# A change to a kernel

A Trainium2 kernel in Tile. Each change is traced through the code before it is run; then its result is given, and at the end why.

## The inputs

From the reference program:

~~~python
D_MODEL = 2048
BATCH = 1
SEQ = 256
DEPTH = 1
S5_WIDTH = D_MODEL // 2
S5_GROUP = 16
S5_GROUPS = S5_WIDTH // S5_GROUP
S5_STATE = 64
S5_DT_MIN = 0.001
S5_DT_MAX = 0.1
DN_HEADS = 8
DN_DK = 128
DN_DV = 128
DN_QK_WIDTH = DN_HEADS * DN_DK
DN_V_WIDTH = DN_HEADS * DN_DV
DN_CONV = 4
DN_CHUNK = 64
DN_DT_MIN = 0.001
DN_DT_MAX = 0.1
FFN_DIM = 5632
FFN_CONV = 3
NORM_EPS = 1e-6
OFF_U = S5_WIDTH
OFF_QKV = OFF_U + 2 * DN_QK_WIDTH + DN_V_WIDTH
OFF_Z = OFF_QKV + DN_V_WIDTH
OFF_BETA = OFF_Z + DN_HEADS
OFF_ALPHA = OFF_BETA + DN_HEADS
OFF_GS = OFF_ALPHA + D_MODEL
N_IN = OFF_GS + D_MODEL
SPLITS = [OFF_U, OFF_QKV, OFF_Z, OFF_BETA, OFF_ALPHA, OFF_GS]
HEAD_DIM_A = 64
HQ_A = 16
HKV_A = 4
GQA_GROUP = HQ_A // HKV_A
WINDOW = 128
ROPE_THETA = 10000.0
H_B = 4
DK_B = D_MODEL // 2 // H_B
DV_B = D_MODEL // H_B
GK_RANK = 16
GK_NORMALIZER = 16.0
CHUNK = 64
D_FF = ((8 * D_MODEL // 3 + 255) // 256) * 256
CONV_WIDTH = 3
EPS = 1e-6
Q_A = HQ_A * HEAD_DIM_A
QK_B = H_B * DK_B
def setup_inputs(seed=0):
    out = dict(first_inputs(seed))
    for name, value in second_inputs(seed + 1).items():
        if name != "x":
            out[name + "_2"] = value
    return out
def setup_inputs(seed=0):
    import zlib
    import numpy as np
    out = dict(_drawn_inputs(seed))
    spreads = {}
    factors = {'mix_norm_w': 3.919,
     's5_log_dt': 35.352,
     's5_a_re': 64.0,
     's5_a_im': 35.064,
     's5_b_re': 48.536,
     's5_b_im': 50.488,
     's5_c_re': 49.088,
     's5_c_im': 49.408,
     'dn_norm_w': 7.907,
     'ffn_norm_w': 3.538,
     'mix_norm_pre_2': 5.133,
     'mix_norm_post_2': 8.0,
     'attn_sinks_2': 64.0,
     'b_gk_2': 4.35,
     'gla_norm_2': 8.0,
     'ffn_norm_pre_2': 21.259,
     'ffn_norm_post_2': 34.486,
     'conv_b_2': 21.312}
    for name, (base, spread) in spreads.items():
        noise = np.random.default_rng([zlib.crc32(name.encode()), seed]).standard_normal(out[name].shape)
        drawn = base * np.exp(spread * noise) if base else spread * noise
        out[name] = jnp.asarray(drawn.astype(out[name].dtype))
    for name, factor in factors.items():
        out[name] = (out[name] * factor).astype(out[name].dtype)
    return out
~~~

## The kernel

This version passes the check below. Parts that the changes do not touch are left out, as marked.

~~~python
import numpy as np
import concourse.bass as bass
import concourse.tile as tile
from concourse import mybir
F32 = mybir.dt.float32
F32R = mybir.dt.float32r
I32 = mybir.dt.int32
A = mybir.AluOpType
AF = mybir.ActivationFunctionType
PSUM = bass.MemoryType.PSUM
DRAM = bass.MemoryType.DRAM
P = 128
L = 256
DM = 2048
KT = DM // P
EPS = 1e-6
NEG = -1.0e30
MAGIC = 12582912.0
PI2 = float(np.float32(6.2831849))
HALF_FF = 22
class Job:
    def __init__(self, name, kt, groups, form="F", k0=0):
        self.name, self.kt, self.groups, self.form, self.k0 = name, kt, groups, form, k0
def _pair(base, n):
    return [[base + 2 * i, base + 2 * i + 1] for i in range(n // 2)]
WIDE = [[4 * i + n for n in range(4)] for i in range(3)] + [[12, 13], [14, 15]]
# ... lines 27 to 58 left out
SOURCE = {
# ... lines 60 to 72 left out
JOB_SRC = {j: s for s, js in SOURCE.items() for j in js}
def chunk_list(job):
    out = []
    for gi, g in enumerate(job.groups):
        step = 16 // len(g)
        for k in range(0, job.kt, step):
            out.append((gi, k, min(step, job.kt - k)))
    return out
def pack_offsets():
    off, sizes = {}, {}
    for j in job_list():
        src = JOB_SRC[j.name]
        at = sizes.get(src, 0)
        for gi, k, nk in chunk_list(j):
            off[j.name, gi, k] = at
            at += P * nk * P * len(j.groups[gi])
        sizes[src] = at
    return off, sizes
QA_HEADS = [0, 4, 1, 5, 2, 6, 3, 7, 8, 12, 9, 13, 10, 14, 11, 15]
def tile_columns(src, w):
    if src == "w_in":
        pad = np.zeros((w.shape[0], P), w.dtype)
        pad[:, 0:8] = w[:, 5120:5128]
        pad[:, 32:40] = w[:, 5128:5136]
        return [w[:, :1024], pad, w[:, 1024:5120], w[:, 5136:]]
    if src == "w_in_2":
        pad = np.zeros((w.shape[0], P), w.dtype)
        pad[:, :16] = w[:, 5632:5648]
        qa = w[:, :1024].reshape(-1, 16, 64)[:, QA_HEADS].reshape(-1, 1024)
        return [qa, w[:, 1024:5632], pad, w[:, 5648:]]
    return [w]
def pack_weights(src, w):
    off, sizes = pack_offsets()
    w = np.ascontiguousarray(w[0])
# ... lines 107 to 109 left out
    tiles = []
# ... lines 111 to 124 left out
def cols(v):
    return np.ascontiguousarray(v.reshape(-1, P).T)
def taps(w):
    k, c = w.shape
    return w.reshape(k, c // P, P).transpose(2, 1, 0).reshape(P, -1)
def rows8(v):
    out = np.zeros((P, 1), v.dtype)
    out[:8, 0] = v
    return out
PV = [
# ... lines 135 to 138 left out
PV_OFF = {}
# ... lines 140 to 143 left out
PV_N = _n
def s5_state(v):
    return np.ascontiguousarray(v.reshape(32, P).T)
def s5_blocks(v):
    out = np.zeros((2, 64, 32, 2, 16), v.dtype)
    v = v.reshape(32, 2, 64, 16)
    for e in range(2):
        out[e, :, :, e, :] = v[:, e].transpose(1, 0, 2)
    return out.reshape(P, 1024)
def constants():
    i = np.arange(P)
    c = {}
    c["ident"] = np.eye(P, dtype=np.float32)
    c["ones"] = np.ones((P, P), np.float32)
    z = np.zeros((P, 16), np.float32)
    z[:, 7] = 1
    c["pick"] = z
    c0 = np.concatenate([c["ident"], c["ones"], z], 1)
    tri = np.where(i[:, None] <= i[None, :], 0.0, NEG)
    a = [tri, np.zeros((P, P))]
    for n in (16, 32, 64):
        bi, bj = i[:, None] // n, i[None, :] // n
        a.append(-((bi == bj + 1) & (bi % 2 == 1)).astype(np.float32))
    a.append(np.broadcast_to(2 * np.arange(P), (P, P)))
    a.append((i[:, None] // 16 == i[None, :] // 16).astype(np.float32))
    ca = np.concatenate(a, 1).astype(np.float32)
    q, kk = i[:, None], i[None, :]
    m = [np.where(kk > q, 0.0, NEG), np.where(kk <= q, 0.0, NEG)]
    m.append(((q // 64 == kk // 64) & (q <= kk)).astype(np.float32))
    m.append(np.broadcast_to((np.arange(L) % 64 != 0), (P, L)))
    sw = np.zeros((P, P))
    for d in range(P):
        if d % 64 < 32:
            sw[d + 32, d] = -1
        else:
            sw[d - 32, d] = 1
    m.append(sw)
    inv = np.float32(10000.0) ** (-np.arange(0, 64, 2, dtype=np.float32) / np.float32(64))
    m.append(inv[i % 32][:, None])
    cb = np.concatenate(m, 1).astype(np.float32)
    return c0, ca, cb
C0_N = 272
CA_N = 768
CB_N = 769
def pieces(v, n):
    out = []
    for _ in range(n):
        m, e = np.frexp(v)
        p = float(np.ldexp(np.trunc(m * 4096), e - 12))
        out.append(p)
        v -= p
    return out, float(v)
class StopBuild(Exception):
    pass
class Kern:
    def __init__(self, tc, ap, taps=None, stop=None):
        self.tc, self.ap, self.nc = tc, ap, tc.nc
        self.taps, self.stop = taps or {}, stop
        self.V, self.S, self.G, self.T = self.nc.vector, self.nc.scalar, self.nc.gpsimd, self.nc.tensor
        self.off, _ = pack_offsets()
        self.jobs = {j.name: j for j in job_list()}
        self.bg = []
        self.rate = {}
        self.fg = []
        self.forced = {}
    def tt(self, out, a, b, op, eng=None):
        (eng or self.V).tensor_tensor(out=out, in0=a, in1=b, op=op)
    def ts(self, out, a, s1, op0, s2=None, op1=None, eng=None):
        kw = {} if op1 is None else dict(op1=op1)
        (eng or self.V).tensor_scalar(out=out, in0=a, scalar1=s1, scalar2=s2, op0=op0, **kw)
    def stt(self, out, a, s, b, op0, op1):
        self.V.scalar_tensor_tensor(out=out, in0=a, scalar=s, in1=b, op0=op0, op1=op1)
    def act(self, out, a, f, scale=1.0, bias=0.0, accum=None):
        kw = {} if accum is None else dict(accum_out=accum)
        self.S.activation(out, a, f, bias=bias, scale=scale, **kw)
    def dma(self, out, a):
        self.nc.sync.dma_start(out, a)
    def tap(self, name, t):
        if name in self.taps:
            self.dma(self.taps[name], t)
    def sbt(self, shape, dt=F32, tag=None, bufs=1, name=None):
        return self.sb.tile(shape, dt, tag=tag, bufs=bufs, name=name or tag)
    def bank(self, i):
        return self.banks[i][:]
    def pv(self, name, i=0, n=1):
        o, _ = PV_OFF[name]
        return self.pvt[:, o + i:o + i + n]
    def step(self):
        for lst in (self.fg, self.bg):
            for g in list(lst):
                try:
                    for _ in range(self.rate.get(id(g), 1)):
                        next(g)
                except StopIteration:
                    lst.remove(g)
    def finish(self, g, why):
        n = 0
        while g in self.bg or g in self.fg:
            self.step()
            n += 1
        if n:
            self.forced[why] = n
    def flush(self):
        while self.fg:
            for g in list(self.fg):
                try:
                    next(g)
                except StopIteration:
                    self.fg.remove(g)
    def spawn(self, g, rate=1):
        self.bg.append(g)
        self.rate[id(g)] = rate
        return g
    MOD_EVERY = {"wout": 2, "up1a": 11, "dw1a": 2, "up1b": 11, "dw1b": 2, "qb": 2, "kb": 2, "vb": 2, "og": 2, "ga": 2, "gb": 2, "wba": 2, "wbb": 2, "wout2": 2}
    def plan(self, names):
# ... lines 259 to 277 left out
        self.dma_at = self.split_at = self.part = 0
    def fetch(self, upto, part=None):
        while self.dma_at < min(upto, len(self.chunks)):
            j, gi, k, nk, nf = self.chunks[self.dma_at]
# ... lines 282 to 327 left out
    def run(self, name, rhs, evac, ready=None):
# ... lines 329 to 332 left out
        T = self.T
        cur = None
        while u < len(self.units) and self.chunks[self.units[u][0]][0] is j:
# ... lines 336 to 342 left out
            if k == 0:
                cur = self.pmain.tile([P, 2, 512], F32, tag="main", bufs=2, name="main")
# ... lines 345 to 369 left out
            if k + nk == j.kt:
                self.fg.append(evac(gi, cur))
    def halves(self, ps, nf=2, out=None):
        lo = self.sbt([P, 2, L], F32, "evlo", 1, "evlo")
        out = self.sbt([P, 2, L], F32, "ev", 3, "ev") if out is None else out
        self.S.copy(lo[:, :nf], ps[:, :nf, L:])
        self.tt(out[:, :nf], ps[:, :nf, :L], lo[:, :nf], A.add)
        return out
    def rsqrt(self, y, x, t):
        self.ts(t.bitcast(I32), x.bitcast(I32), 1, A.logical_shift_right)
        self.ts(y.bitcast(I32), t.bitcast(I32), -1.0, A.mult, 1597463007.0, A.add)
        self.ts(x, x, -0.5, A.mult)
        n = x.shape[1]
        for _ in range(3):
            if n <= 2:
                for c in range(n):
                    c = slice(c, c + 1)
                    self.stt(t[:, c], y[:, c], x[:, c], y[:, c], A.mult, A.mult)
            else:
                self.tt(t, y, y, A.mult)
                self.tt(t, t, x, A.mult)
            self.stt(y, t, 1.5, y, A.add, A.mult)
    def roundn(self, out, a, m=MAGIC, eng=None):
        self.ts(out, a, m, A.add, m, A.subtract, eng)
# ... lines 394 to 406 left out
    def turns(self, th, tmp, hi=None):
# ... lines 408 to 432 left out
        else:
            self.roundn(r, acc)
            self.tt(th, acc, r, A.subtract)
    def token_rows(self, bank, col, acc, n=1):
        for h in range(2):
            self.T.matmul(bank[:, col + h:col + h + 1], acc[:, h * P:h * P + P], self.ones[:, 0:1], start=True, stop=True)
    def spread(self, bank, at, r, dg):
        for h in range(2):
            self.ts(dg[:, h], self.ident, r[:, h:h + 1], A.mult)
        for h in range(2):
            self.T.matmul(bank[:, at + h * P:at + h * P + P], self.ones, dg[:, h], start=True, stop=True)
    def build(self, ctx):
        tc, ap = self.tc, self.ap
        self.RAWB, self.HB = 3, 4
        self.sb = ctx.enter_context(tc.tile_pool(name="sb", bufs=1))
        self.pmain = ctx.enter_context(tc.tile_pool(name="pmain", bufs=2, space=PSUM))
        self.pbg = ctx.enter_context(tc.tile_pool(name="pbg", bufs=1, space=PSUM))
        self.banks = [self.pbg.tile([P, 512], F32, name="bank%d" % i) for i in range(4)]
        self.dr = ctx.enter_context(tc.tile_pool(name="dr", bufs=1, space=DRAM))
        names = [j.name for j in job_list()]
        if self.stop:
            names = names[:names.index(self.stop) + 1]
        self.plan(names)
        self.pvt = self.sbt([P, PV_N], F32, "pv")
        c0 = self.c0 = self.sbt([P, C0_N], F32, "c0")
        self.dma(self.pvt[:, 0:16], ap["pv"][:, 0:16])
        self.ident, self.ones, self.pick = c0[:, 0:128], c0[:, 128:256], c0[:, 256:272]
        self.xs = self.sbt([P, KT, 512], F32R, "xs")
        self.R = self.sbt([P, L], F32, "R")
        self.ss = [self.sbt([P, 2, 8], F32, f"ss{i}") for i in range(2)]
        self.sm = self.sbt([P, 16], F32, "sm")
        self.mod = self.sbt([P, 96], F32, "mod")
        try:
# ... lines 466 to 469 left out
    def dram(self, name, shape):
        return self.dr.tile(shape, F32, tag=name, name=name, bufs=1)
    def xrhs(self, k):
        return self.xs[:, k, :]
    def split_scaled(self, k, x, w):
        hi, lo = self.xs[:, k, 0:L], self.xs[:, k, L:]
        self.act(hi, x, AF.Copy, scale=w)
        self.stt(lo, x, w, hi.bitcast(F32), A.mult, A.subtract)
    def split_into(self, dst, x, scale=1.0):
        hi, lo = dst[:, 0:L], dst[:, L:]
        self.act(hi, x, AF.Copy, scale=scale)
        if scale == 1.0:
            self.tt(lo, x, hi.bitcast(F32), A.subtract)
        else:
            self.stt(lo, x, scale, hi.bitcast(F32), A.mult, A.subtract)
    def rsqrt_mean(self, out, sums):
        sm = self.sm
        self.V.tensor_reduce(out=sm[:, 0:2], in_=sums, op=A.add, axis=mybir.AxisListType.X)
        self.ts(sm[:, 0:2], sm[:, 0:2], 1.0 / DM, A.mult, EPS, A.add)
        self.rsqrt(out, sm[:, 0:2], sm[:, 2:4])
    def row_scale(self, r):
        dg = self.sbt([P, 2, P], F32, "dg")
        self.spread(self.bank(2), 0, r, dg)
        self.S.copy(self.R, self.bank(2)[:, 0:L])
    def square_sums(self, x, sums, quick=False):
        n = x.shape[2]
        for h in range(2):
            t = self.tmp[:, 2560 + 512 * h:2560 + 512 * h + n]
            if quick and h:
                self.V.tensor_tensor_reduce(t, x[:, h], x[:, h], 1.0, 0.0, A.mult, A.add, sums[:, h:h + 1])
            else:
                self.act(t, x[:, h], AF.Square, accum=sums[:, h:h + 1])
    def tiles(self, name, g):
        t = self.jobs[name].groups[g]
        return slice(P * t[0], P * t[-1] + P)
    def to_features(self, i, x):
        b = [self.bank(2 * (i % 2) + n)[:, 0:L] for n in range(2)]
        for n in range(2):
            for h in range(2):
                self.T.transpose(b[n][:, P * h:P * h + P], x[:, h, P * n:P * n + P], self.ident)
        return b
    def rbc(self, n):
        return self.R.unsqueeze(1).to_broadcast([P, n, L])
    def block1(self):
        ap, sm = self.ap, self.sm
        V, S, G, T = self.V, self.S, self.G, self.T
        self.big = self.sbt([P, 11264], F32, "big")
        self.X = self.sbt([P, 4096], F32, "X")
        self.ys32 = self.sbt([P, 4096], F32, "ysp")
        self.small = self.sbt([P, 2048], F32, "small")
        self.tmp = self.sbt([P, 3584], F32, "tmp")
# ... lines 521 to 601 left out
        raw = self.halves(ps)
# ... lines 603 to 618 left out
    def ev_ba(self, g, ps):
        raw = self.halves(ps, 1)
        yield
        self.tt(self.ba, raw[:, 0], self.R, A.mult)
    def ev_qkv(self, t, ps):
        raw = self.halves(ps)
# ... lines 625 to 638 left out
    def ev_z(self, g, ps):
        raw = self.halves(ps)
        yield
        self.tt(raw, raw, self.rbc(2), A.mult)
        yield
        self.act(raw, raw, AF.Silu)
        yield
        yield
        self.dma(self.d_z[g], raw)
        self.z_done += 1
    def ev_gate(self, dst, g, ps):
        raw = self.halves(ps)
        yield
        self.tt(raw, raw, self.rbc(2), A.mult)
        yield
        self.act(raw, raw, AF.Tanh, scale=0.5)
        yield
        self.dma(dst[g], raw)
    def ev_glu(self, f, ps):
        gl = self.tmp[:, 3072 + L * (f % 2):3072 + L * (f % 2) + L]
        self.dma(gl, self.d_gs[f // 2][:, L * (f % 2):L * (f % 2) + L])
        raw = self.halves(ps)
        yield
        self.act(raw[:, 1], raw[:, 1], AF.Tanh, scale=0.5)
        yield
        self.stt(raw[:, 0], raw[:, 1], 1.0, raw[:, 0], A.add, A.mult)
        yield
        self.stt(raw[:, 0], gl, 1.0, raw[:, 0], A.add, A.mult)
        yield
        self.dma(self.d_m1[f], raw[:, 0])
    def merge_load(self, g):
        b = 1024 * (g % 2)
        t = self.tmp[:, b:b + 1024].rearrange("p (a k t) -> p a k t", a=2, t=L)
        self.dma(t[:, 0], self.d_gdn[g].rearrange("p (k t) -> p k t", t=L))
        self.dma(t[:, 1], self.d_m1[2 * g:2 * g + 2].rearrange("k p t -> p k t"))
        self.ml = getattr(self, "ml", {})
        self.ml[g] = t
    def ev_dnp(self, g, ps):
        if g < 7:
            self.merge_load(g + 1)
        t = self.ml.pop(g)
        raw = self.halves(ps)
        yield
        self.stt(raw, t[:, 0], 1.0, raw, A.add, A.mult)
        yield
        self.stt(raw, raw, 2.0, t[:, 1], A.mult, A.add)
        yield
        for i in range(2):
            self.split_into(self.xm[:, 2 * g + i], raw[:, i], 0.25)
    def ev_wout(self, g, ps):
        c = self.tiles("wout", g)
        x = self.x[:, :, c]
        self.tt(x, x, ps[:, :, :x.shape[2]], A.add)
        yield
        self.square_sums(x, self.ss[0][:, :, g])
        for i in range(c.start // L, c.stop // L):
            b = self.to_features(i, self.x[:, :, L * i:L * i + L])
            yield
            for n in range(2):
                self.split_scaled(2 * i + n, b[n], self.pv("ffnw", 2 * i + n))
            yield
    def s5_task(self):
        ap, V, S, G, T = self.ap, self.V, self.S, self.G, self.T
        sp = self.small[:, 0:1280].rearrange("p (a n) -> p a n", n=32)
        c = [sp[:, i] for i in range(40)]
        tmp = self.tmp
# ... lines 705 to 726 left out
        e, k, sg, ph, p2, a = c[10:16]
# ... lines 728 to 770 left out
        def b3(x):
            return x.rearrange("p (s n) -> p s n", n=32)
        def wcol(x):
            return x.unsqueeze(2).to_broadcast([P, 32, 32])
        crb, cib, arb, aib = wcol(cr), wcol(ci), wcol(cv), wcol(sv)
        br, bi = b3(braw[:, 0]), b3(braw[:, 1])
        (v0, w0), (v1, w1) = (tuple(x.rearrange("p (s e n) -> p e s n", e=2, n=32)[:, e] for e in range(2)) for x in wide)
        t3 = b3(tmp[:, 2048:3072])
        c0, c1, c2, c3 = (cmat[:, i] for i in range(4))
        self.ts(c1, c1, -1.0, A.mult)
        def cmul(o, o2, x, y, p, q, op, op2):
            self.tt(o, x, p, A.mult)
            self.tt(t3, y, q, A.mult)
            yield
            self.tt(o, o, t3, op)
            yield
            self.tt(o2, y, p, A.mult)
            self.tt(t3, x, q, A.mult)
            yield
            self.tt(o2, o2, t3, op2)
            yield
# ... lines 792 to 833 left out
        for j in range(8):
            while self.u_done <= j // 2:
                yield
            cs, sn = (cs0, sn0) if j % 2 == 0 else (cs1, sn1)
            bt = bts[j // 4]
            u, ue = self.u[:, j], us[j % 2]
            self.dma(ue, bass.AP(self.d_u.tensor, 32768 * j, [[P, P], [16384, 2], [1, P]]))
            yield
            yield
            for hf in range(2):
                for i in range(2):
                    s = slice(64 * i, 64 * i + 64)
                    for ri in range(2):
                        o = self.bank(i)[:, P * ri:P * ri + P]
                        T.matmul(o, bt[s, j % 4, 2 * hf + ri], ue[s, hf], start=True, stop=True)
                yield
                for i in range(2):
                    n = 2 * hf + i
                    pri = self.bank(i)[:, 0:L].rearrange("p (r t) -> p r t", r=2)
                    for o, y in ((t13, cs), (t42, sn)):
                        self.tt(o[:, :, n], pri, y[:, n:n + 1].to_broadcast([P, 2, P]), A.mult)
                yield
            self.tt(t1, t1, t2, A.add)
# ... lines 857 to 891 left out
    def dn_task(self):
        V, S, G, T = self.V, self.S, self.G, self.T
        self.small = self.sbt([P, 2048], F32, "small")
        sm, tmp, big, X = self.small, self.tmp, self.big, self.X
        rows = sm[0:8, 0:768]
        g0, g1, beta = rows[:, 0:L], rows[:, L:384], rows[:, 384:640]
        ax, tr, ea = sm[0:8, 768:1024], sm[0:8, 1024:1280], sm[0:8, 1280:1281]
        rows16 = sm[0:16, 1288:1544]
        tokc = sm[:, 1544:1576].rearrange("p (a h) -> p a h", h=8)
        n32, x32, t32 = (sm[:, 1576 + 32 * i:1608 + 32 * i] for i in range(3))
        tri = self.pc[:, 0:P]
        lvl = [self.pc[:, 256 + P * i:384 + P * i] for i in range(3)]
        diag = self.pc[:, 640:768]
        self.dma(diag, self.ap["ca"][:, CA_N:CA_N + P])
        h3 = lambda t, n: t.rearrange("p (h n) -> p h n", n=n)
        LT = [h3(big[:, 6144:7680], 384), h3(X[:, 0:1536], 384)]
        AT = [h3(big[:, 7680:9216], 384), h3(X[:, 1536:3072], 384)]
        TD = [h3(big[:, 9216:10240], P), h3(big[:, 2048:3072], P)]
        TT = [h3(big[:, 10240:11264], P), h3(big[:, 3072:4096], P)]
        q, k, v = (self.qkv[:, 8 * i:8 * i + 8] for i in range(3))
        d_row = self.dram("d_row", [8, 1280])
        d_lt = self.dram("d_lt", [P, 2048])
        d_t = self.dram("d_t", [P, L])
        d_tt = self.dram("d_tt", [P, L])
        def pick(h):
            return self.pick[:, 7 - h:15 - h]
        self.act(beta, self.ba[0:8], AF.Tanh, scale=0.5)
        S.copy(ax, self.ba[32:40])
        yield
        self.ts(beta, beta, 0.5, A.mult, 0.5, A.add)
        self.ts(ax, ax, self.pv("dtb")[0:8], A.add)
        yield
        S.copy(rows[:, 640:768], beta[:, P:])
        self.act(tr, ax, AF.Abs)
        self.act(tr, tr, AF.Exp, scale=-1.0)
        self.act(ea, self.pv("alog")[0:8], AF.Exp)
        yield
        self.ts(tr, tr, 1.0, A.add)
        yield
        self.act(tr, tr, AF.Ln)
        yield
        self.stt(ax, ax, 0.0, tr, A.max, A.add)
        self.ts(ax, ax, ea, A.mult, -1.0, A.mult)
        one = self.ones[0:8, 0:1]
        V.tensor_tensor_scan(g0, one.to_broadcast([8, L]), ax, 0.0, A.mult, A.add)
        V.tensor_tensor_scan(g1, one.to_broadcast([8, P]), ax[:, P:], 0.0, A.mult, A.add)
        self.dma(d_row[:, 0:768], rows)
        yield
        bt = self.bank(2)
        for i, x in enumerate((g0[:, 0:P], g1, beta[:, 0:P], beta[:, P:])):
            T.transpose(bt[:, 8 * i:8 * i + 8], x, self.ident[0:8, 0:8])
        yield
        V.tensor_copy(tokc, bt[:, 0:32].rearrange("p (a h) -> p a h", h=8))
        self.ts(tokc[:, 0:2], tokc[:, 0:2], -1.0, A.mult)
        bs = self.bank(3)
        for i, x in enumerate((q, k)):
            for h in range(0, 8, 2):
                sq = tmp[:, 256 * h % 1024:256 * h % 1024 + 512].rearrange("p (k t) -> p k t", t=L)
                self.act(sq, x[:, h:h + 2], AF.Square)
                yield
                for n in range(2):
                    T.matmul(bs[0:8, L * i:L * i + L], pick(h + n), sq[:, n], start=h + n == 0, stop=h + n == 7)
        yield
        sums = tmp[0:8, 1024:1536]
        S.copy(sums, bs[0:8])
        yield
        for i in range(2):
            for hf in range(2):
                c = 16 * hf + 8 * i
                T.transpose(bt[:, c:c + 8], sums[:, L * i + P * hf:L * i + P * hf + P], self.ident[0:8, 0:8])
        yield
        self.ts(x32, bt[:, 0:32], EPS, A.add)
        self.rsqrt(n32, x32, t32)
        nq = n32.rearrange("p (f x h) -> p f x h", f=2, x=2)[:, :, 0]
        self.ts(nq, nq, float(P ** -0.5), A.mult)
        yield
        for hf in range(2):
            T.transpose(bt[0:16, P * hf:P * hf + P], n32[:, 16 * hf:16 * hf + 16], self.ident)
        yield
        S.copy(rows16, bt[0:16, 0:L])
        self.dma(d_row[:, 768:1024], rows16[8:16])
        self.dma(d_row[:, 1024:1280], rows16[0:8])
        yield
        def broadcast(h):
            r = tmp[:, 1280 * (h % 2):1280 * (h % 2) + 1280]
            self.dma(r, bass.AP(d_row.tensor, 1280 * h, [[0, P], [1, 1280]]))
            return r
# ... lines 979 to 1035 left out
        for B in range(2):
# ... lines 1037 to 1040 left out
        Y = [h3(tmp[:, 1536 + 512 * i:2048 + 512 * i], P) for i in range(2)]
# ... lines 1042 to 1060 left out
        def together(gens):
            gens = list(gens)
            while gens:
                for g in list(gens):
                    try:
                        next(g)
                    except StopIteration:
                        gens.remove(g)
                yield
# ... lines 1070 to 1074 left out
        def tail(B):
# ... lines 1076 to 1094 left out
            for p2 in range(2):
                bo = h3((b0, b1)[p2], L)
                for i in range(2):
                    hb = 2 * p2 + i
                    T.matmul(bo[:, i], vh[0][:, hb], AT[B][:, hb, 0:L], start=True, stop=False)
                    T.matmul(bo[:, i, P:], vh[1][:, hb], AT[B][:, hb, L:], start=False, stop=True)
                z = h3((tmp[:, 2560:3072], tmp[:, 1024:1536])[p2], L)
                self.dma(z, h3(self.d_z[2 * B + p2], L))
                zs.append(z)
                yield
                sq = h3(tmp[:, 512 * p2:512 * p2 + 512], L)
                sqs.append(sq)
                self.act(sq, bo, AF.Square)
                S.copy(q[:, 4 * B + 2 * p2:4 * B + 2 * p2 + 2], bo)
                yield
            for hb in range(4):
                T.matmul(b0[0:8, 0:L], pick(hb), sqs[hb // 2][:, hb % 2], start=hb == 0, stop=hb == 3)
            yield
            x8, t8, r8 = ((ax, tr, sm[0:8, 1288:1544]), (sm[0:8, 0:256], sm[0:8, 256:512], sm[0:8, 512:768]))[B]
            self.ts(x8, b0[0:8, 0:L], 1.0 / P, A.mult, EPS, A.add)
            self.rsqrt(r8, x8, t8)
            yield
            for p2 in range(2):
                br = h3((b0, b1)[p2], L)
                for i in range(2):
                    hb = 2 * p2 + i
                    T.matmul(br[:, i], self.ident[0:8, hb:hb + 1].to_broadcast([8, P]), r8, start=True, stop=True)
                a = 4 * B + 2 * p2
                o = q[:, a:a + 2]
                self.stt(o, o, self.pv("dnnorm"), zs[p2], A.mult, A.mult)
                yield
                self.tt(o, o, br, A.mult)
                yield
        for B in range(2):
            yield from tail(B)
    def ffn(self, b):
        for h in "ab":
            act = self.sbt([P, HALF_FF, 512], F32R, "big", name="act" + b + h)
            done = set()
            self.run("up" + b + h, self.xrhs, lambda g, ps: self.ev_up(b, 22 * (h == "b") + g, g, act, done, ps))
            self.run("dw" + b + h, lambda k: act[:, k], lambda g, ps: self.ev_down(b + h, g, ps), lambda k: k in done)
        self.flush()
    def ev_up(self, b, f, i, act, done, ps):
        raw = self.halves(ps)
# ... lines 1139 to 1176 left out
        row = (self.frow if w == "1b" else self.grow)[:, c].unsqueeze(1).to_broadcast(x.shape)
# ... lines 1178 to 1204 left out
    def along_rows(self, v, name, tag):
        b, t = self.bank(3)[0:16, 0:P], self.tmp[0:16, 3328:3456]
        self.T.transpose(b, v, self.ident)
        self.S.copy(t, b)
        d = self.dram("d_" + name, [16, P])
        self.dma(d, t)
        row = self.sbt([P, DM], F32, tag, name=name)
        self.dma(row, bass.AP(d.tensor, 0, [[0, P], [1, DM]]))
        return row
    def modulation(self, i):
        assert self.mods >= 16 * i + 16, (self.mods, i)
        m = self.mod[:, 16 * i:16 * i + 16]
        self.tt(m, m, self.pv("bmod", 16 * i, 16), A.add)
        return m
    def block2(self):
        ap = self.ap
        V, S, G, T = self.V, self.S, self.G, self.T
        self.pc = self.sbt([P, CB_N], F32, "pc", name="pcb")
        self.dma(self.pc, ap["cb"])
        sm = self.sm
# ... lines 1225 to 1236 left out
        def residual():
            for h in range(2):
                for c in range(0, DM, 512):
                    x = self.x[:, h, c:c + 512]
                    self.ts(x, x, sm[:, 4 + h:5 + h], A.mult)
                    self.dma(d_x[:, h, c:c + 512], x)
                    yield
            self.tap("x1", self.x)
        self.fg.append(residual())
        self.big = self.sbt([P, 11264], F32, "big", name="big2")
        big, X = self.big, self.X
        three = lambda t: t.rearrange("p (k t) -> p k t", t=L)
        self.qb, self.kb, self.gb = (three(big[:, 2048 * i:2048 * i + 2048]) for i in range(3))
        self.vb = big[:, 6144:10240].rearrange("p (h n) -> p h n", h=2)
        self.wgk = big[0:16, 10240:11264]
        self.qa, self.ka = three(X[:, 0:2048]), three(X[:, 2048:2560])
        self.va = X[:, 2560:3072].rearrange("p (h n) -> p h n", h=2)
        self.cs, self.sn = X[:, 3072:3328], X[:, 3328:3584]
        self.gklr = X[0:16, 3584:3840]
        self.dma(self.wgk, ap["wgk"])
        self.d_og = self.dram("d_og", [8, P, 512])
        self.d_ga = self.dram("d_ga", [8, P, 512])
        self.d_gb = self.dram("d_gb", [8, P, 512])
        self.d_m2 = self.dram("d_m2", [8, P, 512])
        self.ya = self.sbt([P, 8, 512], F32R, "ysp", name="ya")
        self.run("qa", self.xrhs, lambda g, ps: self.ev_plain(self.qa[:, 2 * g:2 * g + 2], ps))
        self.run("ka", self.xrhs, lambda g, ps: self.ev_plain(self.ka, ps))
        self.run("va", self.xrhs, lambda g, ps: self.ev_tokens(self.va, ps))
        self.flush()
        at = self.spawn(self.attention_task())
# ... lines 1267 to 1319 left out
        for i in range(4):
            c = slice(512 * i, 512 * i + 512)
            for h in range(2):
                x, o = self.x[:, h, c], x2[:, h, c]
                self.stt(o, x, r1[:, h:h + 1], o, A.mult, A.add)
                self.dma(ap["out"][:, h, c], o)
    def ob(self, k):
        h, t = divmod(k, 4)
        return (self.qb if t < 2 else self.kb)[:, 2 * h + t % 2]
    def ev_plain(self, out, ps):
        self.halves(ps, out=out)
        return
        yield
    def ev_tokens(self, out, ps):
        self.S.copy(out, ps[:, :, 0:L])
        return
        yield
    def ev_gk(self, g, ps):
        raw = self.halves(ps, 1)
        yield
        self.G.tensor_copy(self.gklr, raw[0:16, 0])
    def ev_og(self, g, ps):
        raw = self.halves(ps)
        yield
        t = self.tmp[:, 1536 + 512 * (g % 2):2048 + 512 * (g % 2)].rearrange("p (k t) -> p k t", t=L)
        self.act(t, raw, AF.Tanh, scale=0.5)
        yield
        self.stt(t, t, 1.0, raw, A.add, A.mult)
        yield
        self.dma(self.d_og[g], t)
    def ev_gate2(self, dst, g, ps):
        raw = self.halves(ps)
        yield
        self.act(raw, raw, AF.Tanh, scale=0.5)
        yield
        self.dma(dst[g], raw)
    def load(self, g, srcs):
        b = 1536 + 1024 * (g % 2)
        t = self.tmp[:, b:b + 512 * len(srcs)].rearrange("p (a k t) -> p a k t", a=len(srcs), t=L)
        for i, s in enumerate(srcs):
            self.dma(t[:, i], s[g].rearrange("p (k t) -> p k t", t=L))
        self.ml = getattr(self, "ml", {})
        self.ml[g] = t
    def ev_wba(self, g, ps):
        if g < 7:
            self.load(g + 1, [self.d_ga])
        t = self.ml.pop(g)
        raw = self.halves(ps)
        yield
        self.stt(raw, t[:, 0], 1.0, raw, A.add, A.mult)
        yield
        self.dma(self.d_m2[g], raw)
    def ev_wbb(self, g, ps):
        if g < 7:
            self.load(g + 1, [self.d_gb, self.d_m2])
        t = self.ml.pop(g)
        raw = self.halves(ps)
        yield
        self.stt(raw, t[:, 0], 1.0, raw, A.add, A.mult)
        yield
        self.tt(self.merged[:, 2 * g:2 * g + 2], raw, t[:, 1], A.add)
    def ev_wout2(self, g, ps):
        c = self.tiles("wout2", g)
        x = self.x[:, :, c]
        ps = ps[:, :, :x.shape[2]]
        self.square_sums(ps, self.ss[0][:, :, g])
        self.tt(x, ps, self.grow[:, c].unsqueeze(1).to_broadcast(x.shape), A.mult)
        return
        yield
    def attention_task(self):
        V, S, G, T = self.V, self.S, self.G, self.T
        tmp, pc, X = self.tmp, self.pc, self.X
# ... lines 1392 to 1411 left out
        for x in [self.ka] + [self.qa[:, 2 * i:2 * i + 2] for i in range(4)]:
            bk = self.bank(0).rearrange("p (k t) -> p k t", t=L)
            for i in range(2):
                T.matmul(bk[:, i], swap, x[:, i], start=True, stop=True)
            yield
            self.tt(tt, bk, snb, A.mult)
            self.tt(x, x, csb, A.mult)
            yield
            yield
            self.tt(x, x, tt, A.add)
            yield
        self.tap("qa", X[:, 0:2048])
        sm = self.sbt([P, 24], F32, "asm")
        for t in range(8):
            pp = [tmp[:, 384 * e:384 * e + 384] for e in range(2)]
            pt = [tmp[:, 768 + 384 * e:1152 + 384 * e] for e in range(2)]
            kt = t // 4
            bs = [self.bank(0), self.bank(1)]
            for e in range(2):
                s = slice(64 * e, 64 * e + 64)
                T.matmul(bs[e][:, 0:P], self.qa[s, t, 0:P], self.ka[s, kt, 0:P], start=True, stop=True)
                T.matmul(bs[e][:, P:384], self.qa[s, t, P:], self.ka[s, kt], start=True, stop=True)
            yield
            m, nm, den, es = (sm[:, 4 * i:4 * i + 4] for i in range(4))
            for e in range(2):
                sink = self.pv("sinks", 2 * t + e)
                V.tensor_tensor_reduce(pp[e][:, 0:P], bs[e][:, 0:P], mask[:, P:], 0.125, sink, A.add, A.max, m[:, 2 * e:2 * e + 1])
                V.tensor_tensor_reduce(pp[e][:, P:], bs[e][:, P:384], mask, 0.125, sink, A.add, A.max, m[:, 2 * e + 1:2 * e + 2])
                yield
            self.ts(nm, m, -1.0, A.mult)
            yield
            for e in range(2):
                for i, s in ((0, slice(0, P)), (1, slice(P, 384))):
                    c = 2 * e + i
                    self.act(pp[e][:, s], pp[e][:, s], AF.Exp, bias=nm[:, c:c + 1], accum=den[:, c:c + 1])
# ... lines 1447 to 1450 left out
            for e in range(2):
                for i, s in ((0, slice(0, P)), (1, slice(P, 384))):
                    c = 2 * e + i
                    self.ts(pp[e][:, s], pp[e][:, s], den[:, c:c + 1], A.mult)
            yield
            bo = self.bank(3)
            bt = [self.bank(2), self.bank(0)]
            for e in range(2):
                for i in range(3):
                    T.transpose(bt[e][:, P * i:P * i + P], pp[e][:, P * i:P * i + P], self.ident)
            yield
            for e in range(2):
                S.copy(pt[e], bt[e][:, 0:384])
            yield
            for e in range(2):
                s = slice(64 * e, 64 * e + 64)
                v = slice(64 * (2 * kt + e), 64 * (2 * kt + e) + 64)
                T.matmul(bo[s, 0:L], self.va[:, 0, v], pt[e][:, 0:L], start=True, stop=False)
                T.matmul(bo[s, P:L], self.va[:, 1, v], pt[e][:, L:384], start=False, stop=True)
            yield
            self.split_into(self.ya[:, t], bo[:, 0:L])
            yield
    def gla_task(self):
        V, S, G, T = self.V, self.S, self.G, self.T
        tmp, pc, X = self.tmp, self.pc, self.X
        gmask = pc[:, 256:384].bitcast(I32)
        smask = pc[:, 384:640]
        g = self.gb
        for i in range(4):
            bk = self.bank(i % 2).rearrange("p (k t) -> p k t", t=L)
            for n in range(2):
                t = 2 * i + n
                T.matmul(bk[:, n], self.wgk[:, P * t:P * t + P], self.gklr, start=True, stop=True)
            yield
            for n in range(2):
                t = 2 * i + n
                self.act(g[:, t], bk[:, n], AF.Identity, bias=self.pv("bgk", t))
            yield
        ln = X[:, 0:2048].rearrange("p (k t) -> p k t", t=L)
        for i in range(4):
            s = slice(2 * i, 2 * i + 2)
            self.act(ln[:, s], g[:, s], AF.Abs)
            self.act(ln[:, s], ln[:, s], AF.Exp, scale=-1.0)
# ... lines 1494 to 1496 left out
        for i in range(4):
            s = slice(2 * i, 2 * i + 2)
            self.act(ln[:, s], ln[:, s], AF.Ln)
        yield
# ... lines 1501 to 1512 left out
        AT = [X[:, 2560 + 384 * i:2944 + 384 * i] for i in range(2)]
# ... lines 1514 to 1517 left out
        sm = self.sbt([P, 24], F32, "asm")
        dg = self.sbt([P, 2, P], F32, "dg")
        for h in range(4):
# ... lines 1521 to 1546 left out
            for n in range(2):
                c = slice(P * n, P * n + P)
                for kk in range(2):
                    T.matmul(bd[:, c], f2[:, kk, c], f1[:, kk, c], start=kk == 0, stop=kk == 1)
            yield
            for kk in range(2):
                S.copy(qd[:, kk, 0:64], f3[:, kk, 64:128])
                self.ts(qd[:, kk, 64:128], f3[:, kk, 128:192], dc[:, kk, 1:2], A.mult)
                self.ts(qd[:, kk, 128:192], f3[:, kk, 192:256], d12[:, kk:kk + 1], A.mult)
            yield
            for kk in range(2):
                S.copy(f1[:, kk, 0:64], f3[:, kk, 128:192])
                self.ts(f1[:, kk, 64:128], f3[:, kk, 192:256], dc[:, kk, 2:3], A.mult)
            a = AT[h % 2]
            for n in range(2):
                V.copy_predicated(a[:, L * n:L * n + P], gmask, bd[:, P * n:P * n + P])
            yield
            for o, lt, rh in (
                (bc[0:64, 64:256], lambda kk: f4[:, kk, 0:64], lambda kk: qd[:, kk, 0:192]),
                (bc[64:128, 128:256], lambda kk: f4[:, kk, 64:128], lambda kk: f1[:, kk, 0:128]),
                (bc[0:64, 320:384], lambda kk: f4[:, kk, 128:192], lambda kk: f3[:, kk, 192:256]),
            ):
                for kk in range(2):
                    T.matmul(o, lt(kk), rh(kk), start=kk == 0, stop=kk == 1)
            yield
            S.copy(a[0:64, 64:256], bc[0:64, 64:256])
            S.copy(a[64:128, 128:256], bc[64:128, 128:256])
            S.copy(a[0:64, 320:384], bc[0:64, 320:384])
            yield
            bo = [self.bank(2), self.bank(3)]
            for t in range(4):
                o = bo[t // 2][:, L * (t % 2):L * (t % 2) + L]
                v = slice(512 * h + P * t, 512 * h + P * t + P)
                T.matmul(o, self.vb[:, 0, v], a[:, 0:L], start=True, stop=False)
                T.matmul(o[:, P:], self.vb[:, 1, v], a[:, L:], start=False, stop=True)
                if t % 2:
                    yield
            sq = [w[0], w[1]]
            for i, o in enumerate((q, k)):
                b2 = bo[i].rearrange("p (k t) -> p k t", t=L)
# ... lines 1587 to 1642 left out
def kernel(**inputs):
# ... lines 1644 to 1648 left out
    for name, a in arrays(inputs).items():
        feed["in_" + name] = a
        ap[name] = nc.dram_tensor("in_" + name, a.shape, mybir.dt.from_np(a.dtype), kind="ExternalInput").ap()
    ap["out"] = nc.dram_tensor("out_y", (P, 2, DM), F32, kind="ExternalOutput").ap()
# ... lines 1653 to 1659 left out
~~~

## The check

Each version is built for the chip and then run in the instruction-level simulator with its race detector on. The run must end, and the outputs must be finite and agree with the reference within bounds. A version can fail by a data race, a semaphore race, a deadlock, NaN or inf, wrong values, a read of memory that it has not written, or a refusal by the build. The simulator fills memory that was never written with NaN and refuses most reads of bytes that still belong to an earlier tile. Tile gives a tile its slot at its first write; tiles of one tag take their slots in the order in which the code first writes them, while other ready work may be reordered; a deadlock over slots is found when the kernel is built.

## Change 1, to the kernel above

~~~diff
--- before.py
+++ after.py
@@ -97,7 +97,8 @@
         return [w[:, :1024], pad, w[:, 1024:5120], w[:, 5136:]]
     if src == "w_in_2":
         pad = np.zeros((w.shape[0], P), w.dtype)
-        pad[:, :16] = w[:, 5632:5648]
+        for i in range(4):
+            pad[:, 32 * i:32 * i + 16] = w[:, 5632:5648]
         qa = w[:, :1024].reshape(-1, 16, 64)[:, QA_HEADS].reshape(-1, 1024)
         return [qa, w[:, 1024:5632], pad, w[:, 5648:]]
     return [w]
@@ -155,8 +156,8 @@
     c = {}
     c["ident"] = np.eye(P, dtype=np.float32)
     c["ones"] = np.ones((P, P), np.float32)
-    z = np.zeros((P, 16), np.float32)
-    z[:, 7] = 1
+    z = np.zeros((P, 64), np.float32)
+    z[:, 31] = 1
     c["pick"] = z
     c0 = np.concatenate([c["ident"], c["ones"], z], 1)
     tri = np.where(i[:, None] <= i[None, :], 0.0, NEG)
@@ -182,7 +183,7 @@
     m.append(inv[i % 32][:, None])
     cb = np.concatenate(m, 1).astype(np.float32)
     return c0, ca, cb
-C0_N = 272
+C0_N = 320
 CA_N = 768
 CB_N = 769
 def pieces(v, n):
@@ -456,7 +457,7 @@
         self.pvt = self.sbt([P, PV_N], F32, "pv")
         c0 = self.c0 = self.sbt([P, C0_N], F32, "c0")
         self.dma(self.pvt[:, 0:16], ap["pv"][:, 0:16])
-        self.ident, self.ones, self.pick = c0[:, 0:128], c0[:, 128:256], c0[:, 256:272]
+        self.ident, self.ones, self.pick = c0[:, 0:128], c0[:, 128:256], c0[:, 256:320]
         self.xs = self.sbt([P, KT, 512], F32R, "xs")
         self.R = self.sbt([P, L], F32, "R")
         self.ss = [self.sbt([P, 2, 8], F32, f"ss{i}") for i in range(2)]
@@ -841,9 +842,9 @@
             yield
             yield
             for hf in range(2):
-                for i in range(2):
-                    s = slice(64 * i, 64 * i + 64)
-                    for ri in range(2):
+                for ri in range(2):
+                    for i in range(2):
+                        s = slice(64 * i, 64 * i + 64)
                         o = self.bank(i)[:, P * ri:P * ri + P]
                         T.matmul(o, bt[s, j % 4, 2 * hf + ri], ue[s, hf], start=True, stop=True)
                 yield
@@ -913,8 +914,6 @@
         d_lt = self.dram("d_lt", [P, 2048])
         d_t = self.dram("d_t", [P, L])
         d_tt = self.dram("d_tt", [P, L])
-        def pick(h):
-            return self.pick[:, 7 - h:15 - h]
         self.act(beta, self.ba[0:8], AF.Tanh, scale=0.5)
         S.copy(ax, self.ba[32:40])
         yield
@@ -945,22 +944,23 @@
         self.ts(tokc[:, 0:2], tokc[:, 0:2], -1.0, A.mult)
         bs = self.bank(3)
         for i, x in enumerate((q, k)):
-            for h in range(0, 8, 2):
-                sq = tmp[:, 256 * h % 1024:256 * h % 1024 + 512].rearrange("p (k t) -> p k t", t=L)
-                self.act(sq, x[:, h:h + 2], AF.Square)
-                yield
-                for n in range(2):
-                    T.matmul(bs[0:8, L * i:L * i + L], pick(h + n), sq[:, n], start=h + n == 0, stop=h + n == 7)
-        yield
-        sums = tmp[0:8, 1024:1536]
-        S.copy(sums, bs[0:8])
+            for r in range(2):
+                sq = tmp[:, 0:1024].rearrange("p (k t) -> p k t", t=L)
+                for n in range(0, 4, 2):
+                    self.act(sq[:, n:n + 2], x[:, 4 * r + n:4 * r + n + 2], AF.Square)
+                yield
+                for j in range(4):
+                    T.matmul(bs[32 * j:32 * j + 32, L * i:L * i + L], self.pick[:, 31 - r:63 - r], sq[:, j], start=r == 0, stop=r == 1)
+        yield
+        sums = tmp[:, 1024:1536]
+        S.copy(sums, bs)
         yield
         for i in range(2):
             for hf in range(2):
-                c = 16 * hf + 8 * i
-                T.transpose(bt[:, c:c + 8], sums[:, L * i + P * hf:L * i + P * hf + P], self.ident[0:8, 0:8])
-        yield
-        self.ts(x32, bt[:, 0:32], EPS, A.add)
+                c = P * (2 * hf + i)
+                T.transpose(bt[:, c:c + P], sums[:, L * i + P * hf:L * i + P * hf + P], self.ident)
+        yield
+        self.ts(x32.rearrange("p (a r j) -> p a r j", r=2, j=4), bt.rearrange("p (a j r) -> p a r j", j=4, r=32)[:, :, 0:2], EPS, A.add)
         self.rsqrt(n32, x32, t32)
         nq = n32.rearrange("p (f x h) -> p f x h", f=2, x=2)[:, :, 0]
         self.ts(nq, nq, float(P ** -0.5), A.mult)
@@ -1108,17 +1108,18 @@
                 S.copy(q[:, 4 * B + 2 * p2:4 * B + 2 * p2 + 2], bo)
                 yield
             for hb in range(4):
-                T.matmul(b0[0:8, 0:L], pick(hb), sqs[hb // 2][:, hb % 2], start=hb == 0, stop=hb == 3)
-            yield
-            x8, t8, r8 = ((ax, tr, sm[0:8, 1288:1544]), (sm[0:8, 0:256], sm[0:8, 256:512], sm[0:8, 512:768]))[B]
-            self.ts(x8, b0[0:8, 0:L], 1.0 / P, A.mult, EPS, A.add)
+                T.matmul(b0[32 * hb:32 * hb + 32, 0:L], self.ones[:, 0:32], sqs[hb // 2][:, hb % 2], start=True, stop=True)
+            yield
+            x8, t8, r8 = ((sm[:, 768:1024], sm[:, 1024:1280], sm[:, 1288:1544]), (sm[:, 0:256], sm[:, 256:512], sm[:, 512:768]))[B]
+            self.ts(x8, b0[:, 0:L], 1.0 / P, A.mult, EPS, A.add)
             self.rsqrt(r8, x8, t8)
             yield
+            for i in range(2):
+                for p2 in range(2):
+                    s = slice(64 * p2 + 32 * i, 64 * p2 + 32 * i + 32)
+                    T.matmul(h3((b0, b1)[p2], L)[:, i], self.ident[s, s.start:s.start + 1].to_broadcast([32, P]), r8[s], start=True, stop=True)
             for p2 in range(2):
                 br = h3((b0, b1)[p2], L)
-                for i in range(2):
-                    hb = 2 * p2 + i
-                    T.matmul(br[:, i], self.ident[0:8, hb:hb + 1].to_broadcast([8, P]), r8, start=True, stop=True)
                 a = 4 * B + 2 * p2
                 o = q[:, a:a + 2]
                 self.stt(o, o, self.pv("dnnorm"), zs[p2], A.mult, A.mult)
@@ -1248,12 +1249,13 @@
         three = lambda t: t.rearrange("p (k t) -> p k t", t=L)
         self.qb, self.kb, self.gb = (three(big[:, 2048 * i:2048 * i + 2048]) for i in range(3))
         self.vb = big[:, 6144:10240].rearrange("p (h n) -> p h n", h=2)
-        self.wgk = big[0:16, 10240:11264]
+        self.wgk = big[:, 10240:10496]
         self.qa, self.ka = three(X[:, 0:2048]), three(X[:, 2048:2560])
         self.va = X[:, 2560:3072].rearrange("p (h n) -> p h n", h=2)
         self.cs, self.sn = X[:, 3072:3328], X[:, 3328:3584]
-        self.gklr = X[0:16, 3584:3840]
-        self.dma(self.wgk, ap["wgk"])
+        self.gklr = X[:, 3584:3840]
+        for i in range(4):
+            self.dma(self.wgk[32 * i:32 * i + 16], ap["wgk"][:, L * i:L * i + L])
         self.d_og = self.dram("d_og", [8, P, 512])
         self.d_ga = self.dram("d_ga", [8, P, 512])
         self.d_gb = self.dram("d_gb", [8, P, 512])
@@ -1337,7 +1339,7 @@
     def ev_gk(self, g, ps):
         raw = self.halves(ps, 1)
         yield
-        self.G.tensor_copy(self.gklr, raw[0:16, 0])
+        self.G.tensor_copy(self.gklr, raw[:, 0])
     def ev_og(self, g, ps):
         raw = self.halves(ps)
         yield
@@ -1427,10 +1429,11 @@
             pt = [tmp[:, 768 + 384 * e:1152 + 384 * e] for e in range(2)]
             kt = t // 4
             bs = [self.bank(0), self.bank(1)]
-            for e in range(2):
-                s = slice(64 * e, 64 * e + 64)
+            halves = [slice(64 * e, 64 * e + 64) for e in range(2)]
+            for e, s in enumerate(halves):
+                T.matmul(bs[e][:, P:384], self.qa[s, t, P:], self.ka[s, kt], start=True, stop=True)
+            for e, s in enumerate(halves):
                 T.matmul(bs[e][:, 0:P], self.qa[s, t, 0:P], self.ka[s, kt, 0:P], start=True, stop=True)
-                T.matmul(bs[e][:, P:384], self.qa[s, t, P:], self.ka[s, kt], start=True, stop=True)
             yield
             m, nm, den, es = (sm[:, 4 * i:4 * i + 4] for i in range(4))
             for e in range(2):
@@ -1462,11 +1465,11 @@
             for e in range(2):
                 S.copy(pt[e], bt[e][:, 0:384])
             yield
-            for e in range(2):
-                s = slice(64 * e, 64 * e + 64)
-                v = slice(64 * (2 * kt + e), 64 * (2 * kt + e) + 64)
-                T.matmul(bo[s, 0:L], self.va[:, 0, v], pt[e][:, 0:L], start=True, stop=False)
-                T.matmul(bo[s, P:L], self.va[:, 1, v], pt[e][:, L:384], start=False, stop=True)
+            vs = [slice(64 * (2 * kt + e), 64 * (2 * kt + e) + 64) for e in range(2)]
+            for e, s in enumerate(halves):
+                T.matmul(bo[s, 0:L], self.va[:, 0, vs[e]], pt[e][:, 0:L], start=True, stop=False)
+            for e, s in enumerate(halves):
+                T.matmul(bo[s, P:L], self.va[:, 1, vs[e]], pt[e][:, L:384], start=False, stop=True)
             yield
             self.split_into(self.ya[:, t], bo[:, 0:L])
             yield
@@ -1476,12 +1479,13 @@
         gmask = pc[:, 256:384].bitcast(I32)
         smask = pc[:, 384:640]
         g = self.gb
+        for n in range(2):
+            for i in range(4):
+                s = slice(32 * i, 32 * i + 16)
+                T.matmul(self.bank(i)[:, L * n:L * n + L], self.wgk[s, P * n:P * n + P], self.gklr[s], start=True, stop=True)
+        yield
         for i in range(4):
-            bk = self.bank(i % 2).rearrange("p (k t) -> p k t", t=L)
-            for n in range(2):
-                t = 2 * i + n
-                T.matmul(bk[:, n], self.wgk[:, P * t:P * t + P], self.gklr, start=True, stop=True)
-            yield
+            bk = self.bank(i).rearrange("p (k t) -> p k t", t=L)
             for n in range(2):
                 t = 2 * i + n
                 self.act(g[:, t], bk[:, n], AF.Identity, bias=self.pv("bgk", t))
@@ -1561,13 +1565,15 @@
             for n in range(2):
                 V.copy_predicated(a[:, L * n:L * n + P], gmask, bd[:, P * n:P * n + P])
             yield
-            for o, lt, rh in (
+            outs = (
                 (bc[0:64, 64:256], lambda kk: f4[:, kk, 0:64], lambda kk: qd[:, kk, 0:192]),
                 (bc[64:128, 128:256], lambda kk: f4[:, kk, 64:128], lambda kk: f1[:, kk, 0:128]),
                 (bc[0:64, 320:384], lambda kk: f4[:, kk, 128:192], lambda kk: f3[:, kk, 192:256]),
-            ):
+            )
+            for part in (outs[0:2], outs[2:]):
                 for kk in range(2):
-                    T.matmul(o, lt(kk), rh(kk), start=kk == 0, stop=kk == 1)
+                    for o, lt, rh in part:
+                        T.matmul(o, lt(kk), rh(kk), start=kk == 0, stop=kk == 1)
             yield
             S.copy(a[0:64, 64:256], bc[0:64, 64:256])
             S.copy(a[64:128, 128:256], bc[64:128, 128:256])
~~~

### Trace

1. Hunks in order.
- `w_in_2` pad: the 16 gk columns repeated at 0, 32, 64, 96.
- `pick`: 64 wide, ones in column 31; `C0_N` 320; slice `c0[:, 256:320]`.
- `s5_task`: loops swapped, banks 0 and 1.
- `dn_task`: `pick(h)` removed; square sums go to four quadrants of bank 3; full transposes into bank 2; new views for `x32`.
- `tail`: sums by quadrant of `b0`; `x8, t8, r8` on 128 partitions; K=32 broadcast matmuls into `b0`, `b1`.
- `block2`, `ev_gk`: `wgk` as `big[:, 10240:10496]` by four DMAs; `gklr` on 128 partitions.
- `attention_task`: score and value matmuls reordered, banks 0, 1, 3.
- `gla_task`: gate matmuls over banks 0 to 3; `outs` interleaved in `bc`.

2. Constants. 128 + 128 + 64 = 320, matching `C0_N`. `ca` concatenates to 896 columns against `CA_N = 768`; `diag` is loaded from `ca[:, CA_N:CA_N + P]`, the last 128, so the count agrees. The load of `c0` and any other use of `pick` are left out. `pick[:, 31 - r:63 - r]` is 32 wide with its ones at local column r.

3. `s5_task`. Every matmul has `start=True, stop=True`. Partitions 0:64 write bank 0 and partitions 64:128 write bank 1, so each row tile keeps its own bank. The Trainium skill, page "PSUM — Partial Sum Buffer", says a start clears the written-bits of its bank on the quadrants written, not the data, and that a matmul without start adds where the bit is set and overwrites where it is clear. Column block ri=0 therefore survives the start of ri=1.

4. Square sums. i=0, r=0: four squares into `tmp[:, 0:1024]`, then j=0..3 write `bs[32j:32j+32, 0:256]` with start; row 32j receives head j, the other 31 rows zero. Do four open groups in one bank destroy each other? Each start clears only its own quadrant. At r=1 the bits are set, and row 32j+1 gains head 4+j. At i=1 the starts clear the bits over columns 0:256 too, but that group is complete and its data stays. All 128×512 elements are written before `S.copy(sums, bs)`. K is 128 throughout, so these are column tiles only. The rewrite of `sq` at r=1 is a write after read on one tile, which Tile orders.

5. Transposes and `x32`. c = 0, 256 for i=0 and 128, 384 for i=1: bank 2 is filled, block a = 2·hf + i. Inside a block the column is the `sums` partition 32j + r. The view `p (a j r) -> p a r j` cut to r in 0:2 has shape [P, 4, 2, 4]; the output index is 8a + 4r + j = 16·hf + 8i + head, the earlier layout that `nq` and `n32[:, 16 * hf:...]` expect. `tokc` was copied out of `bt[:, 0:32]` earlier in program order. One PSUM input, three free dims, fp32: legal.

6. Tail sums. hb=0..3 write `b0[32hb:32hb+32, 0:256]` with all-ones weights, so every row of quadrant hb holds the sum for head hb. `bo` in `b0` was read by the Square and the copy before this. `ts(x8, b0[:, 0:L], ...)` reads only written elements.

7. Do the widened scratch tiles overlap live data? B=0 uses `sm` columns 768:1024, 1024:1280, 1288:1544; B=1 uses 0:768. `tokc` starts at 1544, `n32` at 1576, `ea` sits at 1280: none is touched. Rows 0:8 of the same columns were overwritten here before; the printed names in those columns (`rows`, `ax`, `tr`, `rows16`) went to `d_row` earlier. `rsqrt` writes `t`, then `y`, from `x`, so each is written before it is read. Uses of other rows in lines 979 to 1094 are left out.

8. Broadcast matmuls. The four trips run:
- i=0, p2=0: s=0:32, output `b0[:, 0:256]`.
- i=0, p2=1: s=64:96, output `b1[:, 0:256]`.
- i=1, p2=0: s=32:64, output `b0[:, 256:512]`.
- i=1, p2=1: s=96:128, output `b1[:, 256:512]`.
The head is 2·p2 + i, as before. `ident[s, s.start]` selects the first row of the slice, and all of `r8[s]` is finite, so the values are right. Both operands start at the same partition, a multiple of 32.

9. Can two row tiles write one bank together? With K=32 the operand start partitions 0, 64, 32, 96 give four distinct row groups. The Trainium skill, page "TensorE: Matmul & The Clock Gate", says matmuls in distinct row groups run concurrently, starting a few nanoseconds apart, while starts and ends stay in program order. Trip 1 (row group 0) and trip 3 (row group 32) both write all 128 partitions of `b0`; trips 2 and 4 do the same to `b1`. Disjoint columns do not help, since the same bank and quadrants are involved. Only one matmul stands between trips 1 and 3, in yet another row group and bank, so it does not hold trip 3 until trip 1 ends. Tile gives two TensorE instructions queue order only, so no data dependency adds a wait. The earlier code used rows 0:8 for all four, one row group. The PSUM page of the Trainium skill states that different row tiles may not access one bank at the same time and that software must separate them. No line does: this is a PSUM bank conflict, first met at B=0.

10. `wgk` and `gklr`. DMA i puts columns 256i:256i+256 on partitions 32i:32i+16. The matmul reads `wgk[s, 128n:128n+128]`, original columns 128(2i+n), tile t = 2i+n, and only the 16 written rows. `gklr[s]` holds the repeated pad columns, copied by GpSimd from SBUF `raw`. The shape of `ap["wgk"]` is set in left-out lines; the old destination implies [16, 1024].

11. Gate matmuls. Row group 32i always writes bank i, for n=0 and n=1, so no bank sees two row groups within this loop. The read `bk[:, n]` of bank i matches t. Banks 2 and 3 are newly used; whether another task holds them then is decided in left-out lines of `block2`.

12. Attention. Scores: e=0 goes to bank 0, e=1 to bank 1, all with start and disjoint columns. Values: e=0 starts quadrants 0 and 1 of bank 3, e=1 starts quadrants 2 and 3, so the second pass adds on columns 128:256 with bits intact. `halves` here is a local name and leaves `self.halves` alone.

13. `outs`. The first part interleaves `bc[0:64, 64:256]` and `bc[64:128, 128:256]`: different quadrants, so the second start leaves the first group's bits. `bc[0:64, 320:384]` starts after the first group has stopped. Values hold.

14. Weighing. Shapes, indices and accumulation flags close in steps 2 to 8 and 10 to 13. The one printed fault is step 9: row groups 0 and 32 into `b0`, and 64 and 96 into `b1`, with nothing but queue order between them. It lies in block 1, ahead of the open question on banks 2 and 3 in `gla_task`. The arithmetic is right, so the version fails only if the detector follows row-tile overlap on TensorE; the interposed matmul leaves some room for a pass. The forecast is a bank conflict reported as a data race.

Verdict before the run: it fails with a data race (chance of passing: 42 in 100).

### Result

The version failed with a data race.

~~~text
PsumBankConflict: PSUM bank conflict (core 0): PE WRITE(bank0_64) and the earlier PE WRITE(bank0_64) both use PSUM bank 4, partitions 0-31, and nothing orders them: the earlier instruction is PE instruction #2379 and engine PE is only synchronized with PE instructions through #2356. PSUM collision: two Tensor Engine matmuls from different row tiles (stationary operands at SBUF partitions 0 and 32, tiling mode 32x128) write the same PSUM bank quadrant (partitions 0-127 and 0-127) without ordering. The PE array runs different row tiles of one tiling mode concurrently; on trn2 this is NRT error 1004 (PSUM_COLLISION) at 4 or more fp32 columns per matmul and silently wrong sums at 1-2 columns.
Prior Instruction I-3953 :  PE Matmult wait:S[DVE_49]>=868 out=[dt.float32@bank0_64_set:[[512, 128], [1, 256]]] in=[dt.float32@small_2830_set+1288:[[2048, 32], [1, 256]], dt.float32@c0_71_set:[[320, 32], [0, 128]]] start_tensor_calc=True stop_tensor_calc=True tile_size=(32, 128) tile_position=(0, 0) 
Current Instruction I-3955 :  PE Matmult out=[dt.float32@bank0_64_set+256:[[512, 128], [1, 256]]] in=[dt.float32@small_2830_set+66824:[[2048, 32], [1, 256]], dt.float32@c0_71_set+10272:[[320, 32], [0, 128]]] start_tensor_calc=True stop_tensor_calc=True tile_size=(32, 128) tile_position=(32, 0)  update:S[PE_49]+=17
~~~

## Trying a fix

Step 9 found it: I-3953 and I-3955 are trips 1 and 3, row tiles 0 and 32, whose offsets 1288 and 66824 differ by 32 rows of 2048. Giving each of these two banks one row tile is one cure; 64-row operands supply that without borrowing banks. No other printed place repeats the slip.

~~~diff
--- before.py
+++ after.py
@@ -1117,6 +1117,7 @@
             for i in range(2):
                 for p2 in range(2):
-                    s = slice(64 * p2 + 32 * i, 64 * p2 + 32 * i + 32)
-                    T.matmul(h3((b0, b1)[p2], L)[:, i], self.ident[s, s.start:s.start + 1].to_broadcast([32, P]), r8[s], start=True, stop=True)
+                    s = slice(64 * p2, 64 * p2 + 64)
+                    c = 64 * p2 + 32 * i
+                    T.matmul(h3((b0, b1)[p2], L)[:, i], self.ident[s, c:c + 1].to_broadcast([64, P]), r8[s], start=True, stop=True)
             for p2 in range(2):
                 br = h3((b0, b1)[p2], L)
~~~

Both writes to `b0` now use rows 0:64 and both to `b1` rows 64:128, so each bank has one row tile. Column `c` of `ident` still selects row 64 * p2 + 32 * i; the 63 other rows of `r8` are written and finite, so they add zeros. The values stay. What remains is a fault that this one hid, chiefly banks 2 and 3 in the gate matmuls of `gla_task`, where `X[:, 0:2048]` reused as `ln` suggests that attention has ended. Chance of passing: 87 in 100.

The patched version passed the check.

The run confirms that one 64-row tile per bank removes the conflict in `b0` and `b1`, and the gate matmuls on banks 2 and 3 pass too; the patched version was not run on a chip. The patch cures the fault. It gives up the 32-row operands and the overlap of the two trips into one bank, while trips into different banks keep distinct row groups. The other hunks passed together, and none was tested alone.

## Why change 1 failed

The deciding rule is in the message and in the Trainium skill, page "PSUM — Partial Sum Buffer": different row tiles may not write one bank and quadrant together, and software must separate them. Before the change all four matmuls read rows 0:8, a single row group. A chip would be harmed too: that page reports error 1004 from four fp32 columns per matmul upward, and these write 256.

The trace in hindsight. Step 9 decided it and holds. Step 7 is false in one detail: of the names it lists, `rows` and `rows16` are sent to `d_row`, while in the printed lines before `tail` `tr` is last read by the `stt` into `ax`, and `ax` by the scans; the verdict does not rest on it. The doubts in step 14 are settled: the detector follows row-tile overlap on TensorE, and the interposed matmul into `b1` orders nothing. Steps 2, 7, 10 and 11 rested partly on left-out lines: the load of `c0`, other rows of `sm`, the shape of `ap["wgk"]`, and the holder of banks 2 and 3 in `gla_task`. The patched version keeps that code unchanged, so the check accepts it; that settles nothing about the chip.

To carry over. When a change slices matmul operands to K below 128 at different start partitions, list each matmul's row group against its output bank and quadrants. Two row tiles of one tiling mode that write one bank and quadrant can collide even on disjoint columns and with another matmul issued between them, unless something, such as a wait, makes the second start after the first has finished.
